# A change to a kernel

A Trainium2 kernel in raw Bass. Each change is traced through the code before it is run; then its result is given, and at the end why.

## The inputs

From the reference program:

~~~python
D_MODEL = 1024
BATCH = 1
SEQ = 256
DEPTH = 2
CTX_LEN = 256
GRID_W = 64
CHUNK = 128
BRANCH_W = 512
N_BRANCH = 3
N_HEADS_RWKV = 8
HEAD_DIM_RWKV = BRANCH_W // N_HEADS_RWKV
DECAY_LORA = 64
AAA_LORA = 64
MV_LORA = 32
GATE_LORA = 128
N_HEADS_RET = 4
HEAD_DIM_RET = BRANCH_W // N_HEADS_RET
N_HEADS_HGRN = 4
HEAD_DIM_HGRN = BRANCH_W // N_HEADS_HGRN
D_FF = 4 * D_MODEL
ROPE_BASE = 10000.0
NORM_EPS = 1e-6
RWKV_LN_EPS = 64e-5
L2_EPS = 1e-12
RWKV_SIZES = (BRANCH_W, BRANCH_W, BRANCH_W, DECAY_LORA, DECAY_LORA, AAA_LORA, AAA_LORA, GATE_LORA)
N_RWKV_IN = 3 * BRANCH_W + 2 * DECAY_LORA + 2 * AAA_LORA + GATE_LORA
N_RET_IN = 4 * BRANCH_W
N_HGRN_IN = 5 * BRANCH_W
N_GATE_IN = N_BRANCH * D_MODEL
N_IN = N_RWKV_IN + N_RET_IN + N_HGRN_IN + N_GATE_IN
kernel_name = 'hybrid_rwkv7_retnet_hgrn2_prefix_dit'
~~~

The reference program's inputs, by name, type and shape:

~~~text
x: float32 [1, 256, 1024]
c: float32 [1, 1024]
ctx: float32 [1, 256, 1024]
c_ctx: float32 [1024]
ada_w: float32 [2, 1024, 6144]
ada_b: float32 [2, 6144]
norm1_w: float32 [2, 1024]
norm2_w: float32 [2, 1024]
w_in: float32 [2, 1024, 9600]
rwkv_mu: float32 [2, 1920]
rwkv_w0: float32 [2, 2, 512]
rwkv_w_up: float32 [2, 2, 64, 512]
rwkv_a0: float32 [2, 2, 512]
rwkv_a_up: float32 [2, 2, 64, 512]
rwkv_g_up: float32 [2, 128, 512]
rwkv_k_k: float32 [2, 512]
rwkv_k_a: float32 [2, 512]
rwkv_r_k: float32 [2, 512]
rwkv_lnx_w: float32 [2, 512]
rwkv_lnx_b: float32 [2, 512]
rwkv_v0: float32 [1, 512]
rwkv_v_down: float32 [1, 1024, 32]
rwkv_v_up: float32 [1, 32, 512]
ret_decay: float32 [2, 2, 4]
hgrn_lb: float32 [2, 2, 512]
hgrn_norm_w: float32 [2, 512]
w_branch: float32 [2, 3, 512, 1024]
w_out: float32 [2, 1024, 1024]
mlp_w1: float32 [2, 1024, 4096]
mlp_w2: float32 [2, 4096, 1024]
final_norm_w: float32 [1024]
~~~

## The kernel

This version passes the check below. Parts that the changes do not touch are left out, as marked.

~~~python
import numpy as np
import concourse.bass as bass
import concourse.mybir as mybir
from contextlib import ExitStack
F32 = mybir.dt.float32
F32R = mybir.dt.float32r
U32 = mybir.dt.uint32
ALU = mybir.AluOpType
ACT = mybir.ActivationFunctionType
P = 128
D = 1024
KT = D // P
N = 512
# ... lines 14 to 16 left out
NT = BW // P
C = 64
M = N // C
FF = 4 * D
GRID = 64
ROWS = (N - NC) // GRID
SLOT = KT * P
RING = 6
# ... lines 25 to 31 stand in the diff
K_EPS = 2560
K_ID2 = 2563
K_SEL = 2627
NCONST = 2635
R_COS, R_SIN, R_LAG = 0, 512, 1024
NRC = 1024 + 6 * 384
PARTS = dict(mu=15, w0=8, a0=8, kk=4, ka=4, rk=4, lnw=4, lnb=4, v0=4, lb=8, hnw=4, n1=8, n2=8, adab=48, dec=8)
COL, NPL = {}, 0
# ... lines 40 to 55 left out
RW_SCR, RW_KK, RW_SQ, RW_KS, RW_VT = 19456, 21504, 22016, 22528, 23040
# ... lines 57 to 97 left out
        for key in split_order(l):
# ... lines 99 to 105 left out
class Steps:
    def __init__(self, ctx, nc, name, log, known):
        self.sem, self.name, self.log, self.known, self.n = ctx.enter_context(nc.semaphore(name)), name, log, known, 0
    def step(self, key=None, by=1):
        self.n += by
        if key is not None:
            self.also(key)
        return by
    def also(self, key):
        assert key not in self.log, key
        self.log[key] = (self.name, self.n)
    def at(self, *key):
        if self.known is None:
            return 1
        name, n = self.known[key]
        assert name == self.name, (key, name, self.name)
        return n
class Banks:
# ... lines 124 to 131 stand in the diff
        return self.get(*key)
    def freed(self):
        if self.known is None or not self.before:
            return [(self.loaded.sem, 16)]
        drained = [self.known[("drained", *key)] for key in self.before]
        return [(self.steps[name].sem, n) for name, n in drained]
    def get(self, *key):
        b = self.first + self.where[key] * self.width
        return self.psum[:, 512 * b:512 * (b + self.width)]
def build_program(nc, known, wts, wsm, vec, con, rcon, xin, xscr, vscr, out):
    log = {}
    with ExitStack() as ctx:
        place = {}
        def sb(name, shape, dt=F32):
            t = ctx.enter_context(nc.sbuf_tensor(name, shape, dt))
            place[name] = nc.sbuf_base - 4 * int(np.prod(shape[1:]))
# ... lines 148 to 153 left out
        kc = sb("constants", [P, NCONST])
# ... lines 155 to 159 left out
        def same_place(of, name, shape, at=0):
# ... lines 161 to 174 left out
        big_filled, wide_filled = counter("big_filled"), counter("wide_filled")
        dense_filled = counter("dense_filled")
        vec_split, act_split = counter("vec_split"), counter("act_split")
        mid_filled, out_filled = counter("mid_filled"), counter("out_filled")
# ... lines 179 to 182 left out
        vec_rwkv, act_rwkv, pool_rwkv = counter("vec_rwkv"), counter("act_rwkv"), counter("pool_rwkv")
# ... lines 184 to 196 left out
        big, first, second = banks(0, 4), banks(0, 1), banks(1, 1)
# ... lines 198 to 204 left out
        def filled_by(key):
            return ada_filled if key[0] == "ada" else big_filled if key[0] in ("small", "rw") else dense_filled
        splits = [key for l in range(L) for key in split_order(l)]
        split_at = {key: i for i, key in enumerate(splits)}
        def wk(off, n=N):
            return work[:, off:off + n]
        def chunks(off, n=64, at=0, step=64, m0=0):
            return work[:, off:off + M * step].rearrange("p (m t) -> p m t", t=step)[:, m0:, at:at + n]
        def kcol(off, n):
            return kc[:, off:off + n]
# ... lines 215 to 222 left out
        ident = kcol(K_ID, P)
        ones = kcol(K_ONE, P)
        bones = kcol(K_BONE, P)
        eps = {"rms": kcol(K_EPS, 1), "ln": kcol(K_EPS + 1, 1), "l2": kcol(K_EPS + 2, 1)}
        segs = [(0, 0, NC), (1, NC, N)]
        def by_blocks(at, other, b, n, within=1):
# ... lines 229 to 254 left out
        def _(eng):
# ... lines 256 to 298 left out
            def sum_over(lhs, rhs, key, n=N):
                ps = big.fill(*key)
                for free in big.freed():
                    eng.wait_ge(*free)
                mm(ps[:, 0:n], lhs, rhs, start=True, stop=True).then_inc(big_filled.sem, big_filled.step(key))
# ... lines 304 to 308 left out
            def per_head(ps, w, lhs, rhs, m0=0):
                for m in range(m0, M):
                    for h in range(2):
                        q = slice(64 * h, 64 * h + 64)
                        last = mm(ps[q, w * m:w * m + w], lhs(q, m), rhs(q, m), start=True, stop=True)
                return last
# ... lines 315 to 322 left out
            def norm(l, which):
# ... lines 324 to 332 left out
                mm(ps[:, 0:t1 - t0], ones, work[:, TN + 512:TN + 512 + t1 - t0], start=False, stop=True).then_inc(
                    out_filled.sem, out_filled.step(("squares summed", l, which)))
# ... lines 335 to 351 left out
                eng.wait_ge(act_cond.sem, act_cond.at("drained", "ada rows", l_, g))
# ... lines 353 to 358 left out
            eng.wait_ge(loaded_vectors.sem, loaded_vectors.at("vectors"))
            eng.wait_ge(act_cond.sem, act_cond.at("cond silu"))
            for l in range(L):
                lo, w, m0 = first_query(l)
                modulation("start", l)
                if l == 0:
                    norm(l, 1)
# ... lines 366 to 371 stand in the diff
                    if what == "P":
                        project(dense, dense_filled, split("ret", l, c, 0), ("rq", l, c), lo)
                        project(dense, dense_filled, split("ret", l, c, 1), ("rk", l, c))
                        modulation("rk", l, c)
                        project(dense, dense_filled, split("ret", l, c, 2), ("rg", l, c), lo)
                    if what == "A":
                        eng.wait_ge(vec_ret.sem, vec_ret.at("roped", l, c))
# ... lines 379 to 397 left out
                        eng.wait_ge(vec_ret.sem, vec_ret.at("drained", "rA", l, c, 2))
                        eng.wait_ge(act_ret.sem, act_ret.at("drained", "rv tile", l, 3))
# ... lines 400 to 410 left out
                    for j in small_after.get((what, c), ()):
                        if j < 3 or l > 0:
                            project(big, big_filled, split("small", l, j), ("small", l, j), lo if j == 2 else 0)
# ... lines 414 to 416 left out
                def low_rank(c, d):
                    q = slice(64 * d, 64 * d + 64)
                    for j, n in enumerate(("zw", "za")):
                        ps = big.fill(n, l, c, d)
                        for free in big.freed():
# ... lines 422 to 424 left out
                        last.then_inc(big_filled.sem, big_filled.step((n, l, c, d)))
                for c in range(NT):
                    wcol = slice(P * c, P * c + P)
                    project(big, big_filled, split("rw", l, c, 1), ("rkv", l, c, 1))
                    project(big, big_filled, split("rw", l, c, 0), ("rkv", l, c, 0), lo)
                    if c == 0:
                        eng.wait_ge(act_rwkv.sem, act_rwkv.at("small ready", l))
                        for d in range(2):
                            low_rank(c, d)
                    ahead_of_sum = 0 if c == 0 else 2 if l == 0 else 5
                    values_slot = split("rw", l, c, 2)
# ... lines 436 to 441 stand in the diff
                        eng.wait_ge(act_rwkv.sem, act_rwkv.at("drained", "small", l, 3))
                        ps = first.fill("vgate", l, c)
                        for free in first.freed():
                            eng.wait_ge(*free)
                        last = mm(ps, wsm_up(work, wcol), work[0:32, RW_VD:RW_VD + N], start=True, stop=True)
                        last.then_inc(big_filled.sem, big_filled.step(("vgate", l, c)))
                    modulation("kk", l, c)
# ... lines 449 to 454 stand in the diff
                        B = RW_D[d]
                        eng.wait_ge(vec_rwkv.sem, vec_rwkv.at("prepared", l, c, d))
                        eng.wait_ge(act_rwkv.sem, act_rwkv.at("edges", l, c, d))
                        eng.wait_ge(pool_rwkv.sem, pool_rwkv.at("b ready", l, c, d))
                        ps = wide.fill("gb", l, c, d)
                        for free in wide.freed():
                            eng.wait_ge(*free)
# ... lines 462 to 465 left out
                        per_head(ps, 64, cell(B + KR, 128), idq).then_inc(mid_filled.sem, mid_filled.step(("tkk", l, c, d)))
# ... lines 467 to 469 left out
                        per_head(ps, 64, cell(B + BT), idq).then_inc(mid_filled.sem, mid_filled.step(("tb", l, c, d)))
                        ps = wide.fill("gk", l, c, d)
                        for free in wide.freed():
                            eng.wait_ge(*free)
                        with_keys_and_queries(ps, cell(B + KTI), B, m0).then_inc(wide_filled.sem, wide_filled.step(("gk", l, c, d)))
                        ps = mid.fill("tk", l, c, d)
                        for free in mid.freed():
                            eng.wait_ge(*free)
                        per_head(ps, 64, cell(B + KTI), idq).then_inc(mid_filled.sem, mid_filled.step(("tk", l, c, d)))
                    eng.wait_ge(vec_rwkv.sem, vec_rwkv.at("v ready", l, c))
# ... lines 480 to 486 stand in the diff
                        eng.wait_ge(vec_rwkv.sem, vec_rwkv.at("drained", "gk", l, c, d))
                        eng.wait_ge(act_rwkv.sem, act_rwkv.at("drained", "vT", l, c))
                        ps = mid.fill("mv", l, c, d)
                        for free in mid.freed():
                            eng.wait_ge(*free)
                        per_head(ps, 64, cell(B + MT), cell(RW_VT)).then_inc(mid_filled.sem, mid_filled.step(("mv", l, c, d)))
                    for j in range(1, 6):
                        for d in range(2):
# ... lines 495 to 500 left out
                            per_head(ps, 64, cell(B + (KTI if j % 2 else BT)), cell(B + TT)).then_inc(mid_filled.sem, mid_filled.step(("Z", l, c, d, j)))
                        for d in range(2):
                            B = RW_D[d]
                            eng.wait_ge(act_rwkv.sem, act_rwkv.at("drained", "Z", l, c, d, j))
                            eng.wait_ge(vec_rwkv.sem, vec_rwkv.at("T transposed", l, c, d, j - 1))
                            if j < 5:
# ... lines 507 to 509 left out
                                per_head(ps, 64, cell(B + RR), cell(B + MT)).then_inc(mid_filled.sem, mid_filled.step(("dT", l, c, d, j)))
# ... lines 511 to 514 left out
                            per_head(ps, 64, cell(B + MT), cell(B + RR)).then_inc(mid_filled.sem, mid_filled.step(("dR", l, c, d, j)))
# ... lines 516 to 519 left out
                    for d in range(2):
                        B = RW_D[d]
                        eng.wait_ge(vec_rwkv.sem, vec_rwkv.at("drained", "dR", l, c, d, 5))
# ... lines 523 to 525 left out
                        per_head(ps, 128, cell(B + RR), cell(B + YK, 128, 0, 128)).then_inc(wide_filled.sem, wide_filled.step(("uk", l, c, d)))
                    for d in range(2):
                        B = RW_D[d]
                        eng.wait_ge(act_rwkv.sem, act_rwkv.at("drained", "uk", l, c, d))
# ... lines 530 to 532 left out
                        per_head(ps, 64, cell(B + LT, 128, 64), cell(B + ABT), m0).then_inc(mid_filled.sem, mid_filled.step(("rr", l, c, d)))
# ... lines 534 to 536 left out
                        per_head(ps, 64, cell(B + LT, 128, 64), cell(B + BTT)).then_inc(mid_filled.sem, mid_filled.step(("pt", l, c, d)))
# ... lines 538 to 541 left out
                    for i in range(M):
                        for d in range(2):
# ... lines 544 to 549 left out
                                    eng.wait_ge(vec_rwkv.sem, vec_rwkv.at("drained", "pt", l, c, d))
# ... lines 551 to 570 left out
                                eng.wait_ge(vec_rwkv.sem, vec_rwkv.at("drained", "rr", l, c, d))
                            for h in range(2):
                                q = slice(64 * h, 64 * h + 64)
                                o = ps[q, 64 * m:64 * m + 64]
                                mm(o, work[q, RW_VT + 64 * m:RW_VT + 64 * m + 64],
                                   work[q, B + AKT + 64 * m:B + AKT + 64 * m + 64], start=True, stop=False)
                                last = mm(o, work[q, B + LT + 128 * m:B + LT + 128 * m + 64],
                                          work[q, B + ABT + 64 * m:B + ABT + 64 * m + 64], start=False, stop=(i == 0))
                                if i > 0:
                                    last = mm(o, work[q, B + YK + 64 * i:B + YK + 64 * i + 64],
                                              work[q, B + KR + 128 * m + 64:B + KR + 128 * m + 128],
# ... lines 582 to 591 stand in the diff
                    sum_over(bones, wk(RW_KS)[:, lo:N], ("bonus", l, c), w)
                    eng.wait_ge(pool_rwkv.sem, pool_rwkv.at("centred squared", l, c))
                    sum_over(bones, wk(RW_SCR + 512)[:, lo:N], ("var", l, c), w)
                    sum_over(work[:, RW_W + 1024 + P * c:RW_W + 1024 + P * c + P], wk(RW_SMALL + 1024)[:, lo:N],
                             ("gate", l, c), w)
                def hdiag(h):
                    eng.wait_ge(vec_hgrn.sem, vec_hgrn.at("hq ready", l, h))
                    ps = mid.fill("hd", l, h)
# ... lines 600 to 636 left out
                    eng.wait_ge(act_hgrn.sem, act_hgrn.at("drained", "hl", l, h, 7))
                    eng.wait_ge(act_hgrn.sem, act_hgrn.at("drained", "hl", l, h, 8))
                    if h == 0:
                        eng.wait_ge(act_hgrn.sem, act_hgrn.at("drained", "hi tile", l, 3))
# ... lines 641 to 671 left out
                eng.wait_ge(act_hgrn.sem, act_hgrn.at("drained", "hf", l, 3, 3))
# ... lines 673 to 727 left out
        def _(eng):
            tt, ts, stt, cp = (nc.vector.tensor_tensor, nc.vector.tensor_scalar, nc.vector.scalar_tensor_tensor,
                               nc.vector.tensor_copy)
            def drain_diag(l, h):
                eng.wait_ge(pool_hgrn.sem, pool_hgrn.at("scores clear", l, h))
                eng.wait_ge(mid_filled.sem, mid_filled.at("hd", l, h))
                msk = kc[:, K_ID:K_ID + P].bitcast(U32).rearrange("p (a t) -> p a t", a=1).broadcast_to([P, 2, P])
# ... lines 735 to 739 left out
                        vec_hgrn.sem, vec_hgrn.step(("drained", "hd", l, h) if half else None))
                    eng.wait_ge(vec_hgrn.sem, vec_hgrn.n)
            def hgrn_tail(l, h):
# ... lines 743 to 746 left out
                stt(o, o, pcol(l, "hnw", h), wk(HG_T + 512 + 512 * (h % 2))[:, lo:N], ALU.mult, ALU.mult).then_inc(
# ... lines 748 to 751 left out
            def add_gated(done, ps, l, tile, x, parts, t0, key):
                for i, (sg, u0, u1) in enumerate(parts):
                    stt(work[:, x + u0:x + u1], ps[:, u0 - t0:u1 - t0], mods[l][:, tile, sg:sg + 1],
                        work[:, x + u0:x + u1], ALU.mult, ALU.add).then_inc(
                            done.sem, done.step(key if i == len(parts) - 1 else None))
                    eng.wait_ge(done.sem, done.n)
            def add_squares(l, which, k):
                if 0 < k < KT - 1:
# ... lines 760 to 762 left out
                    tt(total, total, wk(TN + 512 * (k % 2), n), ALU.add).then_inc(
                        vec_norm.sem, vec_norm.step(("squares added", l, which, k)))
                    eng.wait_ge(vec_norm.sem, vec_norm.n)
            def tail(l, which):
# ... lines 767 to 770 left out
                for k in range(KT):
                    o = TN + 1536 + 512 * (k % 2)
                    if which == 3:
                        stt(wk(X + 512 * k)[:, t0:t1], wk(X + 512 * k)[:, t0:t1],
# ... lines 775 to 818 left out
            tt(t[2], lbs[1], t[0], ALU.subtract).then_inc(vec_cond.sem, vec_cond.step(("lb centred",)))
            eng.wait_ge(vec_cond.sem, vec_cond.n)
            eng.wait_ge(act_cond.sem, act_cond.at("lb exp"))
            tt(t[3], t[1], t[2], ALU.add).then_inc(vec_cond.sem, vec_cond.step())
# ... lines 823 to 829 left out
            tt(t[3], t[1], t[2], ALU.add).then_inc(vec_cond.sem, vec_cond.step())
# ... lines 831 to 835 left out
            ts(dcol(D_OML, 16), dcol(D_LOW, 16), -1.0, 1.0, ALU.mult, ALU.add).then_inc(vec_cond.sem, vec_cond.step())
            eng.wait_ge(vec_cond.sem, vec_cond.n)
            def modulation_columns(l_, g):
# ... lines 839 to 842 left out
                tt(dst, ps, bias, ALU.add).then_inc(vec_cond.sem, vec_cond.step(("drained", "ada columns", l_, g)))
                eng.wait_ge(vec_cond.sem, vec_cond.n)
            def norm_scale(l, dst, sc, w):
                wb = pcol(l, w, 0, 8).rearrange("p (j s) -> p j s", s=1).broadcast_to([P, 8, 2])
                stt(dcol(dst, 16).rearrange("p (j s) -> p j s", s=2), mods[l][:, sc:sc + 8, :], 1.0, wb,
                    ALU.add, ALU.mult).then_inc(vec_cond.sem, vec_cond.step(("norm scale", l, w)))
                eng.wait_ge(vec_cond.sem, vec_cond.n)
            def vectors_derived(l):
# ... lines 851 to 854 left out
                ts(dcol(D_OMU, 15), pcol(l, "mu", 0, 15), -1.0, 1.0, ALU.mult, ALU.add).then_inc(vec_cond.sem, vec_cond.step())
                eng.wait_ge(vec_cond.sem, vec_cond.n)
                ts(dcol(D_OMKA, 4), pcol(l, "ka", 0, 4), -1.0, 1.0, ALU.mult, ALU.add).then_inc(vec_cond.sem, vec_cond.step())
# ... lines 858 to 862 left out
            for l in range(L):
# ... lines 864 to 873 left out
                for what, c in ret_order:
# ... lines 875 to 878 left out
                    if what == "R":
                        if c == 0:
                            eng.wait_ge(loaded_ret_constants.sem, loaded_ret_constants.at("ret constants", l))
                        for i, n in enumerate(("rq", "rk")):
                            eng.wait_ge(act_ret.sem, act_ret.at("drained", n, l, c))
# ... lines 884 to 889 left out
                            tt(x_, x_, rot, ALU.add).then_inc(vec_ret.sem, vec_ret.step(("roped", l, c) if i else None))
                            eng.wait_ge(vec_ret.sem, vec_ret.n)
                            weights_low(split_at["ret", l, c, i] + ahead(l))
                    if (what, c) == ("A", 0):
                        for h in range(4):
# ... lines 895 to 900 left out
                            tt(wk(S, 768), wk(S, 768), wk(RT_A + 768 * h, 768), ALU.add).then_inc(vec_ret.sem, vec_ret.step())
# ... lines 902 to 904 left out
                    if what == "A":
                        S = RT_STRIP + 768 * c
                        for i in range(2):
# ... lines 908 to 918 left out
                            if lo == 0:
                                vec_ret.also(("drained", "rA", l, c, i))
                            elif i == 1:
                                vec_ret.also(("drained", "rA", l, c, 0))
# ... lines 923 to 927 left out
                                        wk(S + 128 - 128 * i, 256), ALU.mult).then_inc(vec_ret.sem, vec_ret.step(("drained", "rA", l, c, 2) if i else None))
# ... lines 929 to 941 left out
                        eng.wait_ge(act_ret.sem, act_ret.at("drained", "rg", l, c))
# ... lines 943 to 945 left out
                def mix(i, dst, key):
                    eng.wait_ge(act_rwkv.sem, act_rwkv.at("raw", l, i))
                    raw = RW_SCR
# ... lines 949 to 951 left out
                    tt(sides.rearrange("p (r t) -> p r t", t=GRID), grid[:, 1:5, 0:64], grid[:, 1:5, 2:66], ALU.add).then_inc(
# ... lines 953 to 955 left out
                    stt(dst[:, NC:N], sides, dcol(D_QMU + i), dst[:, NC:N], ALU.mult, ALU.add).then_inc(vec_rwkv.sem, vec_rwkv.step())
                    eng.wait_ge(vec_rwkv.sem, vec_rwkv.n)
                    eng.wait_ge(pool_rwkv.sem, pool_rwkv.at("neighbours", l, i))
                    if ctx:
                        stt(dst[:, 0:NC], wk(raw + 654, NC), dcol(D_HMU + i), dst[:, 0:NC], ALU.mult, ALU.add).then_inc(vec_rwkv.sem, vec_rwkv.step())
                        eng.wait_ge(vec_rwkv.sem, vec_rwkv.n)
                    stt(dst[:, NC:N], wk(raw + 654 + NC, NC), dcol(D_QMU + i), dst[:, NC:N], ALU.mult, ALU.add).then_inc(vec_rwkv.sem, vec_rwkv.step(key))
# ... lines 963 to 974 left out
                def low_rank_parts(c):
                    for d in range(2):
# ... lines 977 to 980 left out
                        nc.vector.tensor_tensor_scan(G, msk, sg, 0.0, ALU.mult, ALU.add).then_inc(vec_rwkv.sem, vec_rwkv.step(("decay sums", l, c, d)))
                        eng.wait_ge(vec_rwkv.sem, vec_rwkv.n)
                    for d in range(2):
                        B = RW_D[d]
                        eng.wait_ge(act_rwkv.sem, act_rwkv.at("a sigmoid", l, c, d))
                        ts(wk(B + KTI), wk(B + BT), pcol(l, "ka", c), dcol(D_OMKA + c), ALU.mult, ALU.add).then_inc(vec_rwkv.sem, vec_rwkv.step())
                        eng.wait_ge(vec_rwkv.sem, vec_rwkv.n)
                def decayed(c):
                    tt(ks, wk(RW_D[0] + KTI)[:, lo:N], wk(RW_D[1] + KTI)[:, lo:N], ALU.add).then_inc(vec_rwkv.sem, vec_rwkv.step())
# ... lines 990 to 997 left out
                for c in range(NT):
# ... lines 999 to 1027 left out
                    def values():
                        mix(8 + c, vv, ("mixed", l, 8 + c))
                        if l == 0:
                            vec_rwkv.also(("v ready", l, c))
                            return
                        eng.wait_ge(v_back.sem, v_back.at("v first back"))
                        tt(wk(RW_SCR + 512), vfirst[:, c, :], vv, ALU.subtract).then_inc(vec_rwkv.sem, vec_rwkv.step())
                        eng.wait_ge(vec_rwkv.sem, vec_rwkv.n)
                    def values_gated():
                        eng.wait_ge(act_rwkv.sem, act_rwkv.at("vgate sigmoid", l, c))
                        tt(wk(RW_SCR + 512), wk(RW_SCR + 512), wk(RW_SCR), ALU.mult).then_inc(vec_rwkv.sem, vec_rwkv.step())
                        eng.wait_ge(vec_rwkv.sem, vec_rwkv.n)
                        tt(vv, vv, wk(RW_SCR + 512), ALU.add).then_inc(vec_rwkv.sem, vec_rwkv.step(("v ready", l, c)))
                        eng.wait_ge(vec_rwkv.sem, vec_rwkv.n)
                    def first_level(d):
# ... lines 1043 to 1046 left out
                        tt(chunks(B + RR), ident64(kc), chunks(B + BT), ALU.subtract).then_inc(vec_rwkv.sem, vec_rwkv.step(("R first", l, c, d)))
                        eng.wait_ge(vec_rwkv.sem, vec_rwkv.n)
                        vec_rwkv.also(("T transposed", l, c, d, 0))
# ... lines 1050 to 1057 left out
                        tt(chunks(B + ABT, m0=m0), ps[:, m0:, 64:128], over_chunks(kcol(K_INCL + 64 * d, 64), 64, m0), ALU.mult).then_inc(vec_rwkv.sem, vec_rwkv.step(("drained", "gb", l, c, d)))
# ... lines 1059 to 1067 left out
                        tt(chunks(B + AKT, m0=m0), ps[:, m0:, 64:128], over_chunks(kcol(K_INCL + 64 * d, 64), 64, m0), ALU.mult).then_inc(vec_rwkv.sem, vec_rwkv.step(("drained", "gk", l, c, d)))
# ... lines 1069 to 1072 left out
                    for j in range(1, 6):
                        for d in range(2):
# ... lines 1075 to 1077 left out
                            tt(wk(B + o), wk(B + o), mid.get(n, l, c, d, j), ALU.subtract).then_inc(vec_rwkv.sem, vec_rwkv.step(("drained", n, l, c, d, j)))
                            eng.wait_ge(vec_rwkv.sem, vec_rwkv.n)
                            if j < 5:
                                vec_rwkv.also(("T", l, c, d, j))
                                nc.vector.transpose(wk(B + RR), wk(B + TT)).then_inc(vec_rwkv.sem, vec_rwkv.step(("T transposed", l, c, d, j)))
                                eng.wait_ge(vec_rwkv.sem, vec_rwkv.n)
                        if j == 2:
                            tt(ks, ks, k[:, lo:N], ALU.mult).then_inc(vec_rwkv.sem, vec_rwkv.step())
                            eng.wait_ge(vec_rwkv.sem, vec_rwkv.n)
                            stt(ks, ks, pcol(l, "rk", c), r[:, lo:N], ALU.mult, ALU.mult).then_inc(vec_rwkv.sem, vec_rwkv.step(("bonus terms", l, c)))
# ... lines 1088 to 1091 left out
                    for d in range(2):
                        B = RW_D[d]
                        eng.wait_ge(mid_filled.sem, mid_filled.at("rr", l, c, d))
                        tt(chunks(B + KR, 64, 64, 128, m0), chunks(B + KR, 64, 64, 128, m0),
                                    mid.get("rr", l, c, d).rearrange("p (m t) -> p m t", t=64)[:, m0:, :], ALU.add).then_inc(vec_rwkv.sem, vec_rwkv.step(("drained", "rr", l, c, d)))
                        eng.wait_ge(vec_rwkv.sem, vec_rwkv.n)
                        eng.wait_ge(mid_filled.sem, mid_filled.at("pt", l, c, d))
                        tt(chunks(B + MT), ident64(kc), mid.get("pt", l, c, d).rearrange("p (m t) -> p m t", t=64),
                                    ALU.add).then_inc(vec_rwkv.sem, vec_rwkv.step(("drained", "pt", l, c, d)))
                        eng.wait_ge(vec_rwkv.sem, vec_rwkv.n)
                    for i in range(M - 1):
                        for d in range(2):
# ... lines 1104 to 1107 left out
                            ts(wk(B + YK + 64 * (i + 1), 64), mid.get("dS", l, c, d, i)[:, 0:64],
                                        work[:, B + WW + e:B + WW + e + 1], None, ALU.mult).then_inc(vec_rwkv.sem, vec_rwkv.step(("S", l, c, d, i + 1)))
                            eng.wait_ge(vec_rwkv.sem, vec_rwkv.n)
                            vec_rwkv.also(("drained", "dS", l, c, d, i))
                    eng.wait_ge(out_filled.sem, out_filled.at("O", l, c, 0))
                    cp(wk(RW_SCR)[:, lo:N], outb.get("O", l, c, 0)[:, lo:N]).then_inc(vec_rwkv.sem, vec_rwkv.step(("drained", "O", l, c, 0)))
                    eng.wait_ge(vec_rwkv.sem, vec_rwkv.n)
# ... lines 1115 to 1124 stand in the diff
                    tt(wk(RW_SCR + 1536)[:, lo:N], big.get("bonus", l, c)[:, 0:w], vv[:, lo:N], ALU.mult).then_inc(vec_rwkv.sem, vec_rwkv.step(("drained", "bonus", l, c)))
                    eng.wait_ge(vec_rwkv.sem, vec_rwkv.n)
                    eng.wait_ge(act_rwkv.sem, act_rwkv.at("rwkv rms", l, c))
                    tt(wk(RW_SCR)[:, lo:N], wk(RW_SCR)[:, lo:N], wk(RW_SCR + 1024)[:, lo:N], ALU.mult).then_inc(vec_rwkv.sem, vec_rwkv.step())
                    eng.wait_ge(vec_rwkv.sem, vec_rwkv.n)
                    ts(wk(RW_SCR)[:, lo:N], wk(RW_SCR)[:, lo:N], pcol(l, "lnw", c), pcol(l, "lnb", c), ALU.mult, ALU.add).then_inc(vec_rwkv.sem, vec_rwkv.step())
                    eng.wait_ge(vec_rwkv.sem, vec_rwkv.n)
                    tt(wk(RW_SCR)[:, lo:N], wk(RW_SCR)[:, lo:N], wk(RW_SCR + 1536)[:, lo:N], ALU.add).then_inc(vec_rwkv.sem, vec_rwkv.step())
                    eng.wait_ge(vec_rwkv.sem, vec_rwkv.n)
                    eng.wait_ge(big_filled.sem, big_filled.at("gate", l, c))
                    tt(wk(Y[0] + 512 * c)[:, lo:N], wk(RW_SCR)[:, lo:N], big.get("gate", l, c)[:, 0:w], ALU.mult).then_inc(vec_rwkv.sem, vec_rwkv.step(("drained", "gate", l, c)))
# ... lines 1136 to 1140 left out
                for what, h, i in hgrn_order():
# ... lines 1142 to 1152 left out
                    elif what == "S":
# ... lines 1154 to 1163 left out
                        if j < 7:
                            diag = scores_diag(work, h)
                            for half in range(lo // NC, 2):
                                msk = kc[:, K_HLEV + 128 * j:K_HLEV + 128 * j + 128].bitcast(U32) \
# ... lines 1168 to 1197 left out
                for f in range(KT):
                    mg = wk(MG + 512 * f)[:, t0:t1]
                    weights_low(split_at["ga", l, f, 2] + HIGHS)
                    for b in range(3):
                        eng.wait_ge(dense_filled.sem, dense_filled.at("br", l, f, b))
                        eng.wait_ge(act_merge.sem, act_merge.at("drained", "ga", l, f, b))
# ... lines 1204 to 1207 left out
                        if b:
                            tt(mg, mg, o, ALU.add).then_inc(vec_merge.sem, vec_merge.step(("merged", l, f) if b == 2 else None))
# ... lines 1210 to 1229 left out
                for q in range(4):
                    for f in range(8 * q, 8 * q + 8):
                        eng.wait_ge(act_mlp.sem, act_mlp.at("relu", l, f))
                        t = HID_T + 1024 * (f % 2)
                        stt(wk(t + 512, w), dense.get("m1", l, f)[:, 0:w], 0.0, wk(t, w), ALU.max, ALU.mult).then_inc(
                            vec_mlp.sem, vec_mlp.step(("drained", "m1", l, f)))
# ... lines 1236 to 1241 left out
                    for f in range(KT):
                        eng.wait_ge(dense_filled.sem, dense_filled.at("m2", l, q, f))
                        add_gated(vec_mlp, dense.get("m2", l, q, f), l, 40 + f, X + 512 * f, live(l), t0, ("drained", "m2", l, q, f))
                        if q == 3:
                            vec_mlp.also(("drained", "m2", l, f))
# ... lines 1247 to 1252 left out
        def _(eng):
# ... lines 1254 to 1258 left out
            eng.dma_start(kc[:, K_EPS:NCONST], con[:, K_EPS:NCONST]).then_inc(loaded_constants.sem, loaded_constants.step(None, 16))
            eng.dma_start(kc[:, 0:K_STRICT], con[:, 0:K_STRICT]).then_inc(loaded_constants.sem, loaded_constants.step(("constants",), 16))
# ... lines 1261 to 1289 left out
                        eng.wait_ge(vec_merge.sem, vec_merge.at("drained", "ot", l, k))
# ... lines 1291 to 1293 left out
                        eng.wait_ge(vec_mlp.sem, vec_mlp.at("drained", "m2", before, k))
# ... lines 1295 to 1299 left out
            def norm(l, which):
# ... lines 1301 to 1304 left out
                eng.wait_ge(out_filled.sem, out_filled.at("squares summed", l, which))
# ... lines 1306 to 1329 left out
                act_norm.also(("h", l, which))
# ... lines 1331 to 1338 left out
                    act_cond.sem, act_cond.step(("drained", "ada rows", l_, g)))
# ... lines 1340 to 1346 left out
            eng.wait_ge(vec_cond.sem, vec_cond.at("lb centred"))
# ... lines 1348 to 1350 left out
            for l in range(L):
# ... lines 1352 to 1360 left out
                if l == 0:
                    eng.dma_start(kc[:, K_STRICT:K_EPS], con[:, K_STRICT:K_EPS]).then_inc(loaded_masks.sem, loaded_masks.step(("masks",), 16))
# ... lines 1363 to 1369 left out
                    act(wk(RT_V + 512 * i), dense.get("rv tile", l, i), ACT.Copy).then_inc(act_ret.sem, act_ret.step(("drained", "rv tile", l, i)))
# ... lines 1371 to 1384 left out
                                    act_ret.sem, act_ret.step(("drained", n, l, c) if to.start else None))
# ... lines 1386 to 1414 left out
                def raw(i, dst, ps, key):
# ... lines 1416 to 1419 left out
                    grid = wk(RW_SCR + 258, 396).rearrange("p (r t) -> p r t", t=66)[:, 1:5, 1:65]
                    if wants_context(l, i):
                        act(wk(RW_SCR + 1, NC), ps[:, 0:NC], ACT.Copy).then_inc(act_rwkv.sem, act_rwkv.step())
# ... lines 1423 to 1427 left out
                    act_rwkv.also(("own part", l, i))
# ... lines 1429 to 1432 left out
                for j in range(3):
                    eng.wait_ge(big_filled.sem, big_filled.at("small", l, j))
                    raw(12 + j, wk(RW_SMALL + 512 * j), big.get("small", l, j), ("drained", "small", l, j))
                    weights_high(min(split_at["small", l, j] + HIGHS, split_at["rw", l, 0, 2]) + 1)
                if l > 0:
                    eng.wait_ge(big_filled.sem, big_filled.at("small", l, 3))
                    act(work[0:32, RW_VD:RW_VD + N], big.get("small", l, 3)[0:32, :], ACT.Copy).then_inc(act_rwkv.sem, act_rwkv.step(("drained", "small", l, 3)))
# ... lines 1440 to 1447 left out
                for c in range(NT):
                    def low_rank(c, d):
                        B = RW_D[d]
                        eng.wait_ge(big_filled.sem, big_filled.at("zw", l, c, d))
                        act(wk(B + WW), big.get("zw", l, c, d), ACT.Sigmoid, bias=pcol(l, "w0", 4 * d + c)).then_inc(act_rwkv.sem, act_rwkv.step(("drained", "zw", l, c, d)))
                        eng.wait_ge(act_rwkv.sem, act_rwkv.n)
                        act_rwkv.also(("decay sigmoid", l, c, d))
                        eng.wait_ge(big_filled.sem, big_filled.at("za", l, c, d))
                        act(wk(B + BT), big.get("za", l, c, d), ACT.Sigmoid, bias=pcol(l, "a0", 4 * d + c)).then_inc(act_rwkv.sem, act_rwkv.step(("drained", "za", l, c, d)))
                        eng.wait_ge(act_rwkv.sem, act_rwkv.n)
                        act_rwkv.also(("a sigmoid", l, c, d))
                    def project(j):
                        eng.wait_ge(big_filled.sem, big_filled.at("rkv", l, c, j))
                        dst = vfirst[:, c, :] if j == 2 and l == 0 else wk(RW_RKV + 512 * j)
                        raw(4 * j + c, dst, (second if j == 2 else big).get("rkv", l, c, j), ("drained", "rkv", l, c, j))
# ... lines 1463 to 1479 left out
                    eng.wait_ge(big_filled.sem, big_filled.at("kk norm", l, c))
                    rsqrt(act_rwkv, wk(RW_SQ), big.get("kk norm", l, c), 1.0, "l2", ("kk rms", l, c), ("drained", "kk norm", l, c))
# ... lines 1482 to 1487 left out
                    for d in range(2):
                        B = RW_D[d]
                        for n, dst in (("tkk", chunks(B + YK, 64, 64, 128)), ("tb", chunks(B + BTT)), ("tk", chunks(B + KTT))):
                            if l > 0 and d == 1 and n == "tkk":
                                eng.wait_ge(vec_rwkv.sem, vec_rwkv.at("mixed", l, 8 + c))
                                eng.wait_ge(big_filled.sem, big_filled.at("vgate", l, c))
                                act(wk(RW_SCR), first.get("vgate", l, c), ACT.Sigmoid, bias=pcol(l, "v0", c)).then_inc(act_rwkv.sem, act_rwkv.step(("drained", "vgate", l, c)))
                                tables(LOG_EXP)
                                eng.wait_ge(act_rwkv.sem, act_rwkv.n)
                                act_rwkv.also(("vgate sigmoid", l, c))
                            eng.wait_ge(mid_filled.sem, mid_filled.at(n, l, c, d))
                            act(dst, mid.get(n, l, c, d).rearrange("p (m t) -> p m t", t=64), ACT.Copy).then_inc(act_rwkv.sem, act_rwkv.step(("drained", n, l, c, d)))
                            eng.wait_ge(act_rwkv.sem, act_rwkv.n)
                    eng.wait_ge(mid_filled.sem, mid_filled.at("vT", l, c))
                    act(wk(RW_VT), mid.get("vT", l, c), ACT.Copy).then_inc(act_rwkv.sem, act_rwkv.step(("drained", "vT", l, c)))
# ... lines 1503 to 1507 left out
                                     ACT.Copy).then_inc(act_rwkv.sem, act_rwkv.step(("drained", "mv", l, c, d)))
# ... lines 1509 to 1530 left out
                    eng.wait_ge(big_filled.sem, big_filled.at("var", l, c))
                    rsqrt(act_rwkv, wk(RW_SCR + 1024)[:, lo:N], big.get("var", l, c)[:, 0:w], 1.0 / 64, "ln", ("rwkv rms", l, c),
# ... lines 1533 to 1544 left out
                eng.wait_ge(vec_rwkv.sem, vec_rwkv.at("drained", "O", l, 3, 1))
                if l == 0:
                    eng.dma_start(vscr, vfirst[:, :, :]).then_inc(v_saved.sem, v_saved.step(("v first saved",), 16))
                for what, h, i in hgrn_order(forget=True):
# ... lines 1549 to 1557 left out
                                act(wk(HG_V + 512 * i), dense.get("hi tile", l, i), ACT.Copy).then_inc(act_hgrn.sem, act_hgrn.step(("drained", "hi tile", l, i)))
                                eng.wait_ge(act_hgrn.sem, act_hgrn.n)
                    elif what == "P" and i == 1:
# ... lines 1561 to 1567 left out
                            act(K, ps, ACT.Sigmoid, scale=-1.0).then_inc(act_hgrn.sem, act_hgrn.step(("drained", "hf", l, h, dd)))
# ... lines 1569 to 1572 left out
                        elif dd == 2:
                            if h >= 2:
                                eng.wait_ge(mid_filled.sem, mid_filled.at("hd", l, h - 2))
                            act(wk(HG_T + 512 * (h % 2))[:, lo:N], ps[:, 0:w], ACT.Silu).then_inc(act_hgrn.sem, act_hgrn.step(("drained", "hf", l, h, 2)))
                            eng.wait_ge(act_hgrn.sem, act_hgrn.n)
                            act_hgrn.also(("hq silu", l, h))
                        else:
                            act(wk(Y[YH] + 512 * h)[:, lo:N], ps[:, 0:w], ACT.Silu).then_inc(act_hgrn.sem, act_hgrn.step(("drained", "hf", l, h, 3)))
# ... lines 1581 to 1594 left out
                                eng.wait_ge(vec_rwkv.sem, vec_rwkv.at("drained", "gate", l, 3))
# ... lines 1596 to 1610 left out
                                act(wk(A + o, P), ps[:, P * i:P * i + P], ACT.Copy).then_inc(act_hgrn.sem, act_hgrn.step(("drained", "hl", l, h, 7) if i == 3 else None))
# ... lines 1612 to 1614 left out
                                act(wk(A + 512 * i + 256, 256), ps[:, 256 * i:256 * i + 256], ACT.Copy).then_inc(act_hgrn.sem, act_hgrn.step(("drained", "hl", l, h, 8) if i else None))
# ... lines 1616 to 1636 left out
                            eng.wait_ge(vec_merge.sem, vec_merge.at("drained", "br", l, (i - 3) // 3, (i - 3) % 3))
# ... lines 1638 to 1652 left out
                    eng.wait_ge(vec_mlp.sem, vec_mlp.at("drained", "m1", l, f))
# ... lines 1654 to 1676 left out
        def _(eng):
            tt = nc.gpsimd.tensor_tensor
            eng.wait_ge(loaded_constants.sem, loaded_constants.at("constants"))
            for l in range(L):
# ... lines 1681 to 1690 left out
                        eng.wait_ge(vec_ret.sem, vec_ret.at("drained", "rO", l, c))
# ... lines 1692 to 1695 left out
                def pads(c):
                    nc.gpsimd.memset(wk(RW_SCR, 654), 0.0).then_inc(pool_rwkv.sem, pool_rwkv.step(("pads rwkv", l, c)))
                    eng.wait_ge(pool_rwkv.sem, pool_rwkv.n)
                def neighbours(i):
                    eng.wait_ge(act_rwkv.sem, act_rwkv.at("raw", l, i))
                    S = RW_SCR + 654
                    if wants_context(l, i):
                        tt(wk(S, NC), wk(RW_SCR, NC), wk(RW_SCR + 2, NC), ALU.add).then_inc(pool_rwkv.sem, pool_rwkv.step())
                        eng.wait_ge(pool_rwkv.sem, pool_rwkv.n)
                    grid = wk(RW_SCR + 258, 396).rearrange("p (r t) -> p r t", t=66)
                    s3 = wk(S + NC, NC).rearrange("p (r t) -> p r t", t=GRID)
                    tt(s3, grid[:, 0:4, 1:65], grid[:, 2:6, 1:65], ALU.add).then_inc(pool_rwkv.sem, pool_rwkv.step(("neighbours", l, i)))
# ... lines 1708 to 1713 left out
                for c in range(NT):
# ... lines 1715 to 1725 left out
                    for j in range(1, 6):
                        for d in range(2):
                            B = RW_D[d]
                            if j == 1:
                                eng.wait_ge(mid_filled.sem, mid_filled.at("tk", l, c, d))
                                eng.wait_ge(vec_rwkv.sem, vec_rwkv.at("level", l, c, d, 0))
                            elif j == 2:
                                eng.wait_ge(vec_rwkv.sem, vec_rwkv.at("R first", l, c, d))
                            else:
                                eng.wait_ge(mid_filled.sem, mid_filled.at("Z", l, c, d, j - 2))
# ... lines 1736 to 1742 stand in the diff
                        eng.wait_ge(vec_rwkv.sem, vec_rwkv.at("drained", "gate", l, c))
                        pads(c)
                eng.wait_ge(vec_rwkv.sem, vec_rwkv.at("drained", "gate", l, 3))
                for h in range(4):
                    nc.gpsimd.memset(wk(HG_A + 1536 * h, 1536), 0.0).then_inc(pool_hgrn.sem, pool_hgrn.step(("scores clear", l, h)))
                    eng.wait_ge(pool_hgrn.sem, pool_hgrn.n)
                for what, h, i in hgrn_order():
# ... lines 1750 to 1774 left out
                    eng.wait_ge(vec_hgrn.sem, vec_hgrn.at("drained", "hO", l, h))
# ... lines 1776 to 1824 left out
def ident64(kc):
    return kc[:, K_ID2:K_ID2 + C].rearrange("p (a t) -> p a t", a=1).broadcast_to([P, M, C])
def scores_diag(work, h):
    A = HG_A + 1536 * h
    ctx = work[:, A:A + 1280].rearrange("p (i t) -> p i t", t=640)[:, :, 0:P]
    lat = work[:, A + 1024:A + 1024 + 768].rearrange("p (i t) -> p i t", t=384)[:, :, 0:P]
    return ctx, lat
def constants():
    k = np.zeros((P, NCONST), np.float32)
    p = np.arange(P)
    k[:, K_ID:K_ID + P] = np.eye(P)
# ... lines 1836 to 1841 stand in the diff
        k[:, K_LEV + 64 * j:K_LEV + 64 * j + 64] = (s ^ t) >> j == 1
    for j in range(7):
        k[:, K_HLEV + P * j:K_HLEV + P * j + P] = (p[:, None] ^ p[None]) >> j == 1
    t = np.arange(N)
    k[:, K_SCAN:K_SCAN + N] = t % C != 0
    k[:, K_SEL:K_SEL + 8] = (p % 32)[:, None] == np.arange(8)[None]
    k[:, K_EPS], k[:, K_EPS + 1], k[:, K_EPS + 2] = 1e-6, 64e-5, 1e-12
    k[:, K_ID2:K_ID2 + 64] = (p % 64)[:, None] == np.arange(64)[None]
    r = np.zeros((P, NRC), np.float32)
    half = P // 2
    inv = np.float32(10000.0) ** (-np.arange(half, dtype=np.float32) / np.float32(half))
    ang = np.arange(N, dtype=np.float32)[None] * inv[:, None]
    r[:, R_COS:R_COS + N] = np.tile(np.cos(ang), (2, 1))
    r[:, R_SIN:R_SIN + N] = np.concatenate([-np.sin(ang), np.sin(ang)], 0)
    lag = np.arange(384)[None] - P - p[:, None]
    cross = lag + 2 * P
    for i, a in enumerate((np.maximum(lag, 0), np.maximum(-lag, 0), lag >= 0, lag <= 0, cross, N - cross)):
        r[:, R_LAG + 384 * i:R_LAG + 384 * i + 384] = a
    return k, r
def lay_out(inp):
    slots = schedule_slots()
    w = np.zeros((len(slots), P, SLOT), np.float32)
    def tiles(m):
        return m.reshape(m.shape[0] // P, P, m.shape[1] // P, P).transpose(1, 2, 0, 3)
    rw = np.cumsum([0, BW, BW, BW, 128, 128, 128])
# ... lines 1867 to 1869 left out
    for i, (kind, l, *a) in enumerate(slots):
        wi = inp["w_in"][l]
        cut = lambda o: wi[:, o:o + P]
# ... lines 1873 to 1878 left out
        elif kind == "small" and a[0] == 3:
            m = tiles(np.pad(inp["rwkv_v_down"][l - 1], ((0, 0), (0, P - 32))))
# ... lines 1881 to 1890 left out
        elif kind == "br":
            m = np.concatenate([tiles(inp["w_branch"][l, b][:, P * a[0]:P * a[0] + P]).reshape(P, -1)
# ... lines 1893 to 1901 left out
    small = np.zeros((L, P, 2304), np.float32)
# ... lines 1903 to 1909 left out
    vec = np.zeros((P, NPAR), np.float32)
    col = lambda a: np.asarray(a).reshape(-1, P).T
# ... lines 1912 to 1922 left out
    cond = np.stack([inp["c_ctx"], inp["c"][0]])
    vec[:, L * NPL + 8:] = cond.reshape(2, KT, P).transpose(2, 1, 0).reshape(P, 16)
    x = np.concatenate([inp["ctx"][0], inp["x"][0]], 0)
    x = x.T.reshape(KT, P, N).transpose(1, 0, 2).reshape(P, KT * N)
    con, rcon = constants()
    return dict(weights=w, small_weights=small, vectors=vec, constants=con, ret_constants=rcon,
                x=np.ascontiguousarray(x))
def kernel(**inputs):
    import concourse.bacc as bacc
    from concourse.bass_utils import run_bass_kernel_spmd
    inp = {k: np.asarray(v) for k, v in inputs.items()}
# ... lines 1934 to 1946 left out
    return np.ascontiguousarray(r.results[0]["out"].T)[None]
~~~

## The check

Each version is built for the chip and then run in the instruction-level simulator with its race detector on. The run must end, and the outputs must be finite and agree with the reference within bounds. A version can fail by a data race, a semaphore race, a deadlock, NaN or inf, wrong values, a read of memory that it has not written, or a refusal by the build. The simulator fills memory that was never written with NaN and refuses most reads of bytes that still belong to an earlier tile.

## Change 1, to the kernel above

~~~diff
--- before.py
+++ after.py
@@ -25,7 +25,7 @@
 HIGHS = 4
 AHEAD = 3
 DECAY = float(np.exp(-0.5))
-K_ID, K_ONE, K_BONE = 0, 128, 256
+K_ID, K_ONE, K_BONE, K_CENTRE = 0, 128, 256, 384
 K_STRICT, K_INCL, K_LEV = 512, 640, 768
 K_HLEV = 1152
 K_SCAN = 2048
@@ -124,8 +124,12 @@
     def __init__(self, psum, first, n, width, steps, known, loaded, held):
         self.psum, self.first, self.n, self.width, self.steps, self.known = psum, first, n, width, steps, known
         self.loaded, self.held, self.where, self.before = loaded, held, {}, []
+        self.turn = 0
+    def start_at(self, i):
+        self.turn = i
     def fill(self, *key):
-        self.where[key] = len(self.where) % self.n
+        self.where[key] = self.turn % self.n
+        self.turn += 1
         b = self.first + self.where[key] * self.width
         self.before = sorted({self.held[i] for i in range(b, b + self.width) if i in self.held}, key=str)
         self.held.update({i: key for i in range(b, b + self.width)})
@@ -366,6 +370,7 @@
                     modulation_columns(0, 0)
                 for q in range(4):
                     tokens_out("rv", split("rv", l, q), l, q, range(4), True)
+                big.start_at(3 * l)
                 for what, c in ret_order:
                     qk = RT_QK + 1024 * (c % 2)
                     A = RT_A + 1536 * (c % 2)
@@ -436,6 +441,7 @@
                     if ahead_of_sum:
                         project(second, big_filled, values_slot, ("rkv", l, c, 2), 0, range(ahead_of_sum))
                     eng.wait_ge(pool_rwkv.sem, pool_rwkv.at("kk squared", l, c))
+                    big.start_at(2)
                     sum_over(bones, wk(RW_SQ), ("kk norm", l, c))
                     project(second, big_filled, values_slot, ("rkv", l, c, 2), 0, range(ahead_of_sum, KT))
                     if l > 0:
@@ -449,6 +455,7 @@
                     vsrc = (lambda q, m: vfirst[q, c, 64 * m:64 * m + 64]) if l == 0 else (
                         lambda q, m: work[q, RW_RKV + 1024 + 64 * m:RW_RKV + 1024 + 64 * m + 64])
                     idq = lambda q, m: kc[q, K_ID + q.start:K_ID + q.start + 64]
+                    centring = lambda q, m: kc[q, K_CENTRE:K_CENTRE + 64]
                     def cell(off, step=64, at=0, n=64):
                         return lambda q, m: work[q, off + step * m + at:off + step * m + at + n]
                     for d in range(2):
@@ -480,7 +487,7 @@
                     ps = mid.fill("vT", l, c)
                     for free in mid.freed():
                         eng.wait_ge(*free)
-                    per_head(ps, 64, vsrc, idq).then_inc(mid_filled.sem, mid_filled.step(("vT", l, c)))
+                    per_head(ps, 64, vsrc, centring).then_inc(mid_filled.sem, mid_filled.step(("vT", l, c)))
                     modulation("values", l, c)
                     for d in range(2):
                         B = RW_D[d]
@@ -582,10 +589,9 @@
                                               start=False, stop=True)
                             if i == M - 1:
                                 last.then_inc(out_filled.sem, out_filled.step(("O", l, c, d)))
+                    big.start_at(0)
                     if c < NT - 1:
                         low_rank(c + 1, 0)
-                    eng.wait_ge(vec_rwkv.sem, vec_rwkv.at("o summed", l, c))
-                    sum_over(bones, wk(RW_SCR)[:, lo:N], ("mean", l, c), w)
                     if c < NT - 1:
                         low_rank(c + 1, 1)
                     eng.wait_ge(vec_rwkv.sem, vec_rwkv.at("bonus terms", l, c))
@@ -1115,10 +1121,7 @@
                     eng.wait_ge(out_filled.sem, out_filled.at("O", l, c, 1))
                     tt(wk(RW_SCR)[:, lo:N], wk(RW_SCR)[:, lo:N], outb.get("O", l, c, 1)[:, lo:N], ALU.add).then_inc(vec_rwkv.sem, vec_rwkv.step(("drained", "O", l, c, 1)))
                     eng.wait_ge(vec_rwkv.sem, vec_rwkv.n)
-                    vec_rwkv.also(("o summed", l, c))
-                    eng.wait_ge(big_filled.sem, big_filled.at("mean", l, c))
-                    stt(wk(RW_SCR)[:, lo:N], big.get("mean", l, c)[:, 0:w], -1.0 / 64, wk(RW_SCR)[:, lo:N], ALU.mult, ALU.add).then_inc(vec_rwkv.sem, vec_rwkv.step(("drained", "mean", l, c)))
-                    eng.wait_ge(vec_rwkv.sem, vec_rwkv.n)
+                    vec_rwkv.also(("centred", l, c))
                     if c < NT - 1:
                         low_rank_parts(c + 1)
                     eng.wait_ge(big_filled.sem, big_filled.at("bonus", l, c))
@@ -1736,7 +1739,7 @@
                             tt(chunks(B + (KTI if j % 2 else BT)), chunks(B + LT),
                                         over_chunks(kcol(K_LEV + 64 * j, 64), 64), ALU.mult).then_inc(pool_rwkv.sem, pool_rwkv.step(("level", l, c, d, j)))
                             eng.wait_ge(pool_rwkv.sem, pool_rwkv.n)
-                    eng.wait_ge(vec_rwkv.sem, vec_rwkv.at("drained", "mean", l, c))
+                    eng.wait_ge(vec_rwkv.sem, vec_rwkv.at("centred", l, c))
                     tt(wk(RW_SCR + 512)[:, lo:N], wk(RW_SCR)[:, lo:N], wk(RW_SCR)[:, lo:N], ALU.mult).then_inc(pool_rwkv.sem, pool_rwkv.step(("centred squared", l, c)))
                     eng.wait_ge(pool_rwkv.sem, pool_rwkv.n)
                     if c < NT - 1:
@@ -1836,6 +1839,7 @@
     k[:, K_ONE:K_ONE + P] = 1
     k[:, K_BONE:K_BONE + P] = p[:, None] // 64 == p[None] // 64
     s, t = (p % 64)[:, None], np.arange(64)[None]
+    k[:, K_CENTRE:K_CENTRE + 64] = (s == t) - np.float32(1 / 64)
     k[:, K_STRICT:K_STRICT + 64], k[:, K_STRICT + 64:K_STRICT + 128] = s < t, s > t
     k[:, K_INCL:K_INCL + 64], k[:, K_INCL + 64:K_INCL + 128] = s <= t, s >= t
     for j in range(6):
~~~

### Trace

**Step 1. The hunks.**
- `K_CENTRE = 384` names constant columns 384..447.
- `Banks` gets `turn` and `start_at`; `fill` places by `turn % n` instead of `len(self.where) % n`.
- `big.start_at(3 * l)` comes before the retention loop, `start_at(2)` before "kk norm", `start_at(0)` after the last O group.
- `centring` replaces `idq` as the moving operand of the "vT" matmuls.
- PE loses the wait on "o summed" and the "mean" sum.
- VectorE loses the wait on "mean" and the subtraction, and logs "centred" at the count of ("drained","O",l,c,1).
- GpSimd waits on "centred" instead of ("drained","mean").
- `constants()` fills K_CENTRE.

**Step 2. The constant.** Are columns 384..447 free and loaded? K_BONE covers 256..383 and K_STRICT starts at 512, so no printed name overlaps. `kc[:, 0:K_STRICT]` is loaded under "constants", together with the identity. `s` and `t` are defined on the line above, shapes [128,1] and [1,64]; a bool array minus a float32 is legal. Row p holds 63/64 at column p%64 and -1/64 elsewhere, both exact in binary.

**Step 3. Operand shape.** `centring` gives `kc[q, 384:448]`, 64 partitions from 0 or 64 and 64 columns, the same shape and start partitions as `idq`. Both heads use the same columns, correct because the pattern repeats by p%64. Output is `ps[q, 64m:64m+64]`, unchanged.

**Step 4. Arithmetic.** A matmul computes lhsT.T @ rhs. Here lhsT is v as [dims, tokens], so the result is V^T(I - J/64), with J all ones: each token's v minus its mean over the head's 64 dims. Does every term of O carry that factor?
- The direct term has `RW_VT` as lhsT, so dims are output rows.
- "mv" has `cell(RW_VT)` as rhs, so its columns are centred; "uk" multiplies from the left and keeps columns.
- The O term from `B + LT` takes 64 columns, and the state term takes `YK + 64 * i` as lhsT. The dS matmuls are left out; the state is linear in v, with v dims in its columns.

The sum over dims of O is therefore zero up to rounding, as after the old subtraction. The bonus multiplies `vv`, not `RW_VT`, so it keeps the uncentred v. `vfirst` is not altered either. The values agree.

**Step 5. Placement in layer 0.** big has banks 0..3, first is bank 0, second is bank 1.
- small 0,1,2 → 0,1,2; c=0: rkv1 → 3, rkv0 → 0; zw,za(0,0) → 1,2; zw,za(0,1) → 3,0. All as before.
- "kk norm" → 2 (was index 9, bank 1). Its holder is za(0,0).
- Values → bank 1, holder zw(0,0).
- After `start_at(0)`: zw(1,0) → 0, za(1,0) → 1, zw(1,1) → 2, za(1,1) → 3, bonus → 0, var → 1, gate → 2.
- c=1: rkv1 → 3, rkv0 → 0, values → 1, kk norm → 2, and so on round.
- c=3: bonus 0, var 1, gate 2, with holders rkv0, values and uk(3,1).

Does "kk norm" land in the bank where values are half accumulated for c≥1? Values sit in bank 1 and kk norm in 2, so the partial sum is not cleared. The `first_mm` zero region is one bank, by the Trainium skill's PSUM page.

**Step 6. Placement in layer 1.** The old count at the end of layer 0 was 3 + (2+4+1+8) + 11 + 11 + 7 = 47, counting the printed fills, and 47 % 4 = 3. `start_at(3)` gives small 0..3 → 3,0,1,2 and rkv → 3,0, the former places. vgate takes bank 0: at c=0 the holder is za(0,1), at c≥1 it is rkv0(c).

**Step 7. Can a drain wait close a cycle?** `freed` waits for drains of the new holders.
- bonus waits for zw(c+1,0) and var for za(c+1,0). Old bonus at c=0 had index 15, bank 3, whose holder was za(1,0) at index 11. ACT therefore already drained zw and za of d=0 before PE filled bonus, and ACT issues in order. There is no cycle.
- gate waits for zw(c+1,1). ACT needs zw(c+1,1) and at most var before that drain, both issued before gate.
- rkv0(c+1) waits for bonus(c), values(c+1) for var(c), kk norm(c+1) for gate(c). VectorE and ACT finish these in iteration c, and GpSimd already waits for gate(c) before `pads`.
- vgate waits for rkv0(c). PE's first "gb" needs the prepared queries and comes after vgate, and ACT's vgate sigmoid stands in the d=1 "tkk" slot. The rkv0 drain sits in left-out lines, but it must precede anything from gb, so nothing it needs lies beyond vgate.

**Step 8. Removed waits on PE.** "o summed" also held `low_rank(c+1, 1)` back. What does its earlier issue expose? It reads RW_SMALL and writes banks 2 and 3, guarded by `freed`. ACT then writes B+WW and B+BT for d=1. The last printed VectorE read of WW is the `ts` for state M-1, and PE needs that state for the last O group before issuing these matmuls. PE reads of BT lie earlier in the matmul stream, and MATMULs complete in program order. The overwrite is still ordered.

**Step 9. Removed wait on VectorE.** `low_rank_parts(c + 1)` writes B+KTI. VectorE has waited for ("O",l,c,0) and ("O",l,c,1), after every Z, dT, uk, rr, pt and dS matmul of this c. Only `low_rank(c+1,0)` lay between that and "mean", and VectorE waits for "a sigmoid" itself. That order holds.

**Step 10. GpSimd.** "centred" equals the increment of the add of O(d=1), the last writer of RW_SCR. GpSimd reads RW_SCR and writes RW_SCR+512. No mean matmul reads RW_SCR any more. VectorE next writes RW_SCR after "rwkv rms", which follows var, which follows "centred squared"; the write after read is ordered.

**Step 11. Names.** No printed line still asks for "mean" or "o summed". ACT lines 1509 to 1530 are left out and nothing is assumed of them. `also` logs a new key once per (l,c), so the duplicate assertion does not fire. `where` is keyed, so later `get` calls find the new banks.

**Step 12. Weighing.** No fault is found. The riskiest point is the new bank rotation beside the half-filled values bank; `big.start_at(2)` with the drain waits in `freed` closes it. The earlier KTI overwrite is closed by the wait on ("O", l, c, 1). The forecast is that the version passes.

Verdict before the run: it passes the check (chance of passing: 90 in 100).

### Result

The version passed the check.

## Why change 1 passed

A near version deadlocked:

~~~text
DeadlockException: Deadlock detected!
simulate(): machine quiescent with 49 timeline(s) still parked — deadlock:
  core 0 I-17944: parked on SemWait { wait: SyncWait { sync_type: semaphore, id: 116, ant_name: Some("act_rwkv"), wait_mode: sem_ge_imm, wait_value: Some(115), wait_reg: None }, receive_overhead_ns: 7 }
  core 0 I-23289: parked on SemWait { wait: SyncWait { sync_type: semaphore, id: 100, ant_name: Some("big_filled"), wait_mode: sem_ge_imm, wait_value: Some(32), wait_reg: None }, receive_overhead_ns: 8 }
[cut]
~~~

From that version to this one:

~~~diff
--- before.py
+++ after.py
@@ -125,6 +125,10 @@
         self.psum, self.first, self.n, self.width, self.steps, self.known = psum, first, n, width, steps, known
         self.loaded, self.held, self.where, self.before = loaded, held, {}, []
+        self.turn = 0
+    def start_at(self, i):
+        self.turn = i
     def fill(self, *key):
-        self.where[key] = len(self.where) % self.n
+        self.where[key] = self.turn % self.n
+        self.turn += 1
         b = self.first + self.where[key] * self.width
         self.before = sorted({self.held[i] for i in range(b, b + self.width) if i in self.held}, key=str)
@@ -367,4 +371,5 @@
                 for q in range(4):
                     tokens_out("rv", split("rv", l, q), l, q, range(4), True)
+                big.start_at(3 * l)
                 for what, c in ret_order:
                     qk = RT_QK + 1024 * (c % 2)
@@ -437,4 +442,5 @@
                         project(second, big_filled, values_slot, ("rkv", l, c, 2), 0, range(ahead_of_sum))
                     eng.wait_ge(pool_rwkv.sem, pool_rwkv.at("kk squared", l, c))
+                    big.start_at(2)
                     sum_over(bones, wk(RW_SQ), ("kk norm", l, c))
                     project(second, big_filled, values_slot, ("rkv", l, c, 2), 0, range(ahead_of_sum, KT))
@@ -584,4 +590,5 @@
                             if i == M - 1:
                                 last.then_inc(out_filled.sem, out_filled.step(("O", l, c, d)))
+                    big.start_at(0)
                     if c < NT - 1:
                         low_rank(c + 1, 0)
~~~

The easiest break is at "kk norm". For c ≥ 1 PE begins the values group in `second` (bank 1) with `range(ahead_of_sum)`, then issues `sum_over(bones, wk(RW_SQ), ...)`, and only afterwards finishes the values. If the sum lands in bank 1, `big.freed()` waits for the drain of values, whose last matmuls stand behind that wait on PE's queue. `big.start_at(2)` puts the sum in bank 2 every time.

The near version kept `len(self.where) % self.n` with "mean" gone. In layer 0 its "kk norm" indices are 9, 19, 29 and 39, so banks 1, 3, 1 and 3. At c = 0 `ahead_of_sum` is 0, which is harmless; at c = 2 the cycle closes. Counting `big_filled` increments gives 29 through gate(1), then rkv1 30, rkv0 31 and kk norm 32. That is the value I-23289 waits for, likely ACT's wait before `rsqrt`. The wait on `act_rwkv` 115 is likely VectorE's wait for "kk rms", held up behind ACT's wait; left-out lines prevent that count.

Before the change, "mean" made the indices 9, 20, 31 and 42, so banks 1, 0, 3 and 2, clear of bank 1 whenever c ≥ 1. The rule comes from the code; the message agrees.

On a chip. No chip run of this version is shown, and a pass in the simulator leaves that open.

The trace in hindsight. The forecast was right. Step 5 decided it: it asked whether "kk norm" lands in the half-accumulated bank and placed it in bank 2 for every c ≥ 1. Its danger was named as a cleared partial sum; the near version shows that the drain wait stops first, as a deadlock. Recounting 47 fills, index 15 for the old bonus, and the layer 1 banks 3, 0, 1, 2 agrees. Step 4 (dS matmuls), step 7 (the drain of rkv0 and ACT's order before var and gate) and step 11 (ACT's left-out lines) rested partly on unseen code; the pass settles them for the simulator.

To carry over. When a change adds or removes a fill from a counted bank rotation, recompute every later bank. Check above all any fill issued between the two halves of another accumulation, since its drain wait can then depend on matmuls queued behind it.
